# A change to a kernel

A Trainium2 kernel in raw Bass. Each change is traced through the code before it is run; then its result is given, and at the end why.

## The inputs

From the reference program:

~~~python
D_MODEL = 1024
BATCH = 1
SEQ = 256
DEPTH = 2
GRID_W = 64
CTX_LEN = 256
N_MIXERS = 4
Q_BLOCK = 128
ROPE_BASE = 10000.0
EPS = 1e-6
ADA_CHUNKS = 6
RET_HEADS = 4
RET_DK = D_MODEL // RET_HEADS
RET_DV = 2 * RET_DK
RET_CHUNK = 128
DIFF_HEADS = 8
DIFF_DH = D_MODEL // (2 * DIFF_HEADS)
DIFF_DV = 2 * DIFF_DH
NA_HEADS = 16
NA_DH = D_MODEL // NA_HEADS
NA_WIN_H = 8
NA_WIN_W = 16
MLA_HEADS = 16
MLA_Q_RANK = 256
MLA_KV_RANK = 128
MLA_NOPE = 64
MLA_ROPE = 32
MLA_V = 64
MLA_QK = MLA_NOPE + MLA_ROPE
FFN_HIDDEN = -(-8 * D_MODEL // (3 * 256)) * 256
N_MIXERS_2 = 2
D_FF = 4 * D_MODEL
CONV_WIDTH = 31
CONV_DIM = D_MODEL
MLSTM_INNER = 2 * D_MODEL
MLSTM_HEADS = 4
MLSTM_HEAD_DIM = MLSTM_INNER // MLSTM_HEADS
QKV_CONV_WIDTH = 5
CHUNK = 128
N_A = (DEPTH + 1) // 2
N_B = DEPTH // 2
ALPHA = (2 * DEPTH) ** 0.25
BETA = (8 * DEPTH) ** -0.25
LN_EPS = 1e-5
_drawn_inputs = setup_inputs
def setup_inputs(seed=0):
    out = dict(first_inputs(seed))
    for name, value in second_inputs(seed + 1).items():
        if name != "x":
            out[name + "_2"] = value
    return out
def setup_inputs(seed=0):
    import zlib
    import numpy as np
    out = dict(_drawn_inputs(seed))
    spreads = {}
    factors = {'ret_norm_g': 8.0,
     'diff_q_norm_g': 8.0,
     'diff_k_norm_g': 8.0,
     'diff_lambda': 8.0,
     'diff_subln_g': 24.052,
     'ada_b_2': 2.995,
     'conv_b_pw1_2': 8.0,
     'conv_b_dw_2': 8.0,
     'conv_ln_g_2': 35.719,
     'conv_ln_b_2': 41.824,
     'conv_b_pw2_2': 22.635,
     'ml_b_conv_2': 8.0,
     'ml_b_o_2': 26.115,
     'ml_gn_g_2': 28.546,
     'ml_skip_2': 28.586}
    for name, (base, spread) in spreads.items():
        noise = np.random.default_rng([zlib.crc32(name.encode()), seed]).standard_normal(out[name].shape)
        drawn = base * np.exp(spread * noise) if base else spread * noise
        out[name] = __import__('jax').numpy.asarray(drawn.astype(out[name].dtype))
    for name, factor in factors.items():
        out[name] = (out[name] * factor).astype(out[name].dtype)
    return out
~~~

## The kernel

This version passes the check below. Parts that the changes do not touch are left out, as marked.

~~~python
import math
from contextlib import ExitStack
import numpy as np
import concourse.bass as bass
from concourse import mybir
P = 128
D = 1024
LAT = 256
CTX = 256
TOK = LAT + CTX
DC = D // P
GRID_W = 64
# ... lines 13 to 70 left out
def program(nc, weights, ada, c_rows_d, x_t, ctx2_t, vecs_d, consts_d, ret_rope_d, ret_decay_d, diff_tab_d, lam_d,
# ... lines 72 to 77 left out
    MUL, ADD, SUB, MAX, MIN = ALU.mult, ALU.add, ALU.subtract, ALU.max, ALU.min
    ctx = ExitStack()
    with ctx:
# ... lines 81 to 88 left out
        H_AT, ARENA, TMP_AT, CONST_AT = 64 * K, 96 * K, 192 * K, 202 * K
# ... lines 90 to 110 left out
        QK = at("ret_qk_sb", [P, 16, TOK], ARENA)
# ... lines 112 to 189 left out
        def S(name):
            if name not in sems:
                sems[name] = ctx.enter_context(nc.semaphore(name))
            return sems[name]
# ... lines 194 to 203 left out
        def tmp(i, n=512):
            return TMP[:, 512 * i:512 * i + n]
# ... lines 206 to 280 left out
            load_phase("ret_out", 16, 32, AREA_B)
            sp.wait_ge(S("x_upd"), DC)
            sp.dma_start(x_spill, X[:, :, :]).then_inc(S("stored"), 16)
            sp.wait_ge(S("stored"), 32)
            sp.wait_ge(S("raw_done"), 2 * DC)
            rows_and_ada(48, 1, AREA_G)
            load_phase("ffn0_in", 32, 48, AREA_G)
            rows_and_ada(80, 3, AREA_G)
            load_phase("ffn0_in", 12, 80, AREA_G, at_tile=32)
            sp.wait_ge(S("tile_done"), FIRST["ffn0_out"])
            rows_and_ada(92, 3, AREA_B)
            sp.dma_start(X[:, :, :], x_spill).then_inc(S("x_back"), 16)
            load_phase("ffn0_out", 22, 92, AREA_B)
            load_phase("diff_qk")
            load_phase("diff_v")
            load_phase("diff_out")
            load_phase("ffn1_in")
            rows_and_ada(114, 3, AREA_E)
            load_phase("ffn1_out", 6, 114, AREA_E)
            load_phase("pw1")
            load_phase("pw2")
            rows_and_ada(120, 3, AREA_F)
            load_phase("mlp0a_in", 16, 120, AREA_F, goes_on=True)
            load_phase("mlp0a_out", 16, 136, AREA_F, goes_on=True)
            load_phase("mlp0b_in", 16, 152, AREA_F, goes_on=True)
            load_phase("mlp0b_out", 8, 168, AREA_F)
            for ph, _ in PHASES[PHASES.index(("up_x", 16)):]:
                load_phase(ph)
            sp.wait_ge(S("x_final"), DC)
            sp.dma_start(out_d, X[:, :, 0:LAT]).then_inc(S("stored"), 16)
            sp.wait_ge(S("stored"), 48)
        @block.gpsimd
        def _(pool):
            pool.dma_start(VECS[:, :], vecs_d).then_inc(S("vecs_in"), 16)
            pool.dma_start(X[:, :, :], x_t).then_inc(S("x_in"), 16)
            pool.dma_start(IDENT[:, :], consts_d[0]).then_inc(S("consts_in"), 16)
            pool.dma_start(ONES[:, :], consts_d[1]).then_inc(S("consts_in"), 16)
            pool.dma_start(ROPE[:, :, :, :], ret_rope_d).then_inc(S("consts_in"), 16)
            def lo_split(m, T):
                for c in range(DC):
                    pool.wait_ge(S("h_hi_done"), m * DC + c + 1)
                    pool.tensor_tensor(HLO[:, c, 0:T], hbuf(c, T), HHI[:, c, 0:T].bitcast(F32), SUB)\
                        .then_inc(S("h_lo_done"), 1)
            for n in range(LOOKAHEAD):
                pool.wait_ge(S("w_hi_done"), n + 1)
# ... lines 326 to 338 stand in the diff
                pool.wait_ge(S("dqk_rot"), u + 1)
                own(pool.tensor_tensor(dst, dst, D_COS, MUL))
                pool.wait_ge(S("dqk_sin"), u + 1)
                pool.tensor_tensor(dst, dst, DRT[:, u % 2, :], ADD).then_inc(S("dqk_rope"), 1)
            for h in range(DIFF_HEADS):
                pool.wait_ge(S("do_hi_done"), h + 1)
                pool.tensor_tensor(DOLO[:, h, :], DO[:, h, :], DOHI[:, h, :].bitcast(F32), SUB)\
                    .then_inc(S("do_lo_done"), 1)
            lo_split(3, LAT)
            pool.wait_ge(S("h_lo_done"), 3 * DC)
            pool.dma_start(X[:, :, LAT:TOK], ctx2_t).then_inc(S("ctx2_in"), 16)
            pool.wait_ge(S("tile_done"), FIRST["ffn1_out"] + COUNT["ffn1_out"])
            pool.memset(CIN[:, :, :], 0.0).then_inc(S("conv_zero"), 1)
            lo_split(4, TOK)
            for p in range(DC):
                if p >= 2:
                    pool.wait_ge(S("conv_acc_done"), p - 1)
                acc = CACCP[:, p % 2, :]
                for j in range(1, POOL_TAPS):
                    n = POOL_TAPS * p + j
                    pool.wait_ge(S("tap_done"), n + 1)
                    first = CTAP[:, (n - 1) % TAP_RING, :] if j == 1 else acc
                    own(pool.tensor_tensor(acc, first, CTAP[:, n % TAP_RING, :], ADD))
            def relu_lo(j, T):
                for n in range(2):
                    def tile(t, i, s, done=16 * (2 * j + n)):
                        pool.wait_ge(S("m_sq_done"), t + (done + 1))
                        pool.wait_ge(S("m_hi_done"), t + (done + 1))
                        pool.tensor_tensor(MLO[:, t, 0:T], tmp(s % 2, T), MHI[:, t, 0:T].bitcast(F32), SUB)\
                            .then_inc(S("mlp_free"), 1)
                    tiles(pool, 16, 8, tile)
            lo_split(5, TOK)
            relu_lo(0, TOK)
            lo_split(6, TOK)
            pool.dma_start(X[:, 0:3, LAT:TOK], w_gate_d).then_inc(S("ml_tables_in"), 16)
            pool.wait_ge(S("z_free"), 8 + MLC)
            pool.dma_start(z_spill, MZ[:, :, :]).then_inc(S("z_spilled"), 16)
            pool.wait_ge(S("z_spilled"), 16)
            pool.dma_start(BO[:, :], b_o_d).then_inc(S("ml_tables_in"), 16)
            pool.wait_ge(S("v_done"), 16)
            pool.dma_start(v_spill, MV[:, :, :]).then_inc(S("v_spilled"), 16)
            for g in range(4):
                pool.wait_ge(S("o_done"), 4 * (g + 1))
                pool.dma_start(o_spill[:, :, 1024 * g:1024 * (g + 1)], MOG[:, g % 2, :, :])\
# ... lines 383 to 403 left out
            lo_split(7, LAT)
            relu_lo(1, LAT)
        @block.tensor
        def _(pe):
# ... lines 408 to 421 left out
                    pe.wait_ge(S(free[s % kinds]), i * (body // kinds) + (granted + s // kinds + 1))
                    if upd0 is not None and isinstance(t, int) and t < 8:
                        pe.wait_ge(S("x_upd"), upd0 + t + 1)
                    for k in range(DC):
                        last = split_mm(PS[bank][:, 0:T], w(slot, k * P, P), (HHI[:, k, 0:T], HLO[:, k, 0:T]),
                                        k == 0, k == DC - 1)
                    last.then_inc(S("tile_done"), 1)
                for s in range(LOOKAHEAD):
                    pe.wait_ge(S("w_lo_done"), g0 + s + 1)
                    pe.wait_ge(S(free[s % kinds]), granted + s // kinds + 1)
                if upd0 is not None:
                    pe.wait_ge(S("x_upd"), upd0 + LOOKAHEAD)
                for k in range(DC):
                    pe.wait_ge(S("h_lo_done"), m * DC + k + 1)
                    for s in range(LOOKAHEAD):
                        last = split_mm(PS[s][:, 0:T], w((g0 + s) % SLOTS, k * P, P),
                                        (HHI[:, k, 0:T], HLO[:, k, 0:T]), k == 0, k == DC - 1)
                        if k == DC - 1:
                            last.then_inc(S("tile_done"), 1)
                for s in range(LOOKAHEAD, body):
                    tile(s, 0, s)
                n = COUNT[ph] // body
                if n > 2:
                    with pe.Fori(1, n) as i:
                        for s in range(body):
                            tile(i * body + s, i, s)
                for t in range(n * body if n > 2 else body, COUNT[ph]):
                    tile(t, t // body, t % body)
            def gemm_cols(ph, T, hi, lo, ready, ready_base, bank_left=None):
                g0, n = FIRST[ph], COUNT[ph]
                for k in range(n):
                    slot = (g0 + k) % SLOTS
                    pe.wait_ge(S("w_lo_done"), g0 + k + 1)
                    pe.wait_ge(S(ready), ready_base + k + 1)
                    for o in range(DC):
                        if k == 0 and bank_left is not None:
                            pe.wait_ge(S(bank_left[0]), bank_left[1] + o + 1)
                        last = split_mm(PS[o][:, 0:T], w(slot, o * P, P), (hi[:, k, 0:T], lo[:, k, 0:T]),
                                        k == 0, k == n - 1)
                        if k == n - 1 and o < DC - 1:
                            last.then_inc(S("bank_done"), 1)
                    last.then_inc(S("tile_done"), 1)
            def gemm_tokens(ph, group, n_k, hi, lo, n_t, bank0, first_wait):
                g0 = FIRST[ph] + group * n_k
# ... lines 466 to 476 stand in the diff
                                last.then_inc(S("bank_done"), 1)
                    last.then_inc(S("tile_done"), 1)
            def square_sums(q, T, bank):
                for c in range(DC):
                    pe.wait_ge(S("sq_done"), q * DC + c + 1)
                    mm(PS[bank][:, 0:T], ONES[:, :], tmp(3 + c % 2, T), start=c == 0, stop=c == DC - 1)\
                        .then_inc(S("sq_used"), 1)
            def feature_sums(z, T, ready, ready_base, bank):
                for c in range(DC):
                    pe.wait_ge(S(ready), ready_base + c + 1)
                    last = mm(PS[bank][:, 0:T], ONES[:, :], z[:, c, 0:T], start=c == 0, stop=c == DC - 1)
                last.then_inc(S("ln_sum_done"), 1)
            pe.wait_ge(S("consts_in"), 48)
            square_sums(0, TOK, 0)
# ... lines 491 to 500 stand in the diff
            gemm_rows("ret_g", TOK, 0, ["rg_free"])
            pe.wait_ge(S("rg_free"), 8 + 16)
            pe.wait_ge(S("qk_rope_done"), 16)
            for h in range(RET_HEADS):
                if h:
                    pe.wait_ge(S("att_done"), 3 * h)
                for b, (key0, q0) in enumerate(((0, 0), (LAT, 0), (LAT, LAT))):
                    for j in range(2):
                        for d in range(2):
                            last = mm(PS[b][:, j * LAT:(j + 1) * LAT],
                                      QK[:, 8 + 2 * h + d, key0 + j * P:key0 + (j + 1) * P],
                                      QK[:, 2 * h + d, q0:q0 + LAT], start=d == 0, stop=d == 1)
                    last.then_inc(S("score_done"), 1)
                def ret_values(t):
                    pe.wait_ge(S("att_done"), 3 * h + (2 if t < 2 else 3))
                    if h:
                        pe.wait_ge(S("on_done"), 4 * (h - 1) + t + 1)
                    i0 = (t % 2) * P
                    keys = ((0, 0), (1, 1), (2, 2), (3, 3)) if t < 2 else ((4, 2), (5, 3))
                    for n, (a, v) in enumerate(keys):
                        last = mm(PS[3 + t][:, :], ATT[:, a, i0:i0 + P], RV[:, v, 512 * h:512 * (h + 1)],
                                  start=n == 0, stop=n == len(keys) - 1)
                    last.then_inc(S("ret_o_done"), 1)
                for t in range(4):
                    ret_values(t)
                for t in range(4):
                    pe.wait_ge(S("on_done"), 4 * h + t + 1)
                    if h or t:
                        pe.wait_ge(S("ret_y_done"), 4 * h + t)
                    for f in range(4):
                        last = nc.tensor.transpose(PS[7][:, f * P:(f + 1) * P], ON[:, t % 2, f * P:(f + 1) * P],
                                                   IDENT[:, :])
                    last.then_inc(S("on_t_done"), 1)
            pe.wait_ge(S("ret_y_done"), 16)
            gemm_cols("ret_out", TOK, YHI, YLO, "ret_y_lo_done", 0)
            def ffn(layer, T, q, m, xbase, in_free):
                pe.wait_ge(S("x_upd"), xbase)
                square_sums(q, T, 0)
                pe.wait_ge(S("var_done"), q + 1)
                gemm_rows(f"ffn{layer}_in", T, m, in_free)
                for name in in_free:
                    pe.wait_ge(S(name), 4 + 22)
                fhi, flo = (FHI, FLO) if layer == 0 else (FHI1, FLO1)
                gemm_cols(f"ffn{layer}_out", T, fhi, flo, "f_lo_done", FFN_C * layer)
            ffn(0, TOK, 1, 1, 8, ["ffn0_a_free", "ffn0_g_free"])
# ... lines 546 to 552 stand in the diff
                    for a in range(LOOKAHEAD):
                        pe.wait_ge(S("w_lo_done"), g0 + a + 1)
                    for k in range(DC):
                        pe.wait_ge(S("h_lo_done"), 2 * DC + k + 1)
                        for a in range(LOOKAHEAD):
                            last = split_mm(PS[a][:, :], w((g0 + a) % SLOTS, k * P, P), (HHI[:, k, :], HLO[:, k, :]),
                                            k == 0, k == DC - 1)
                            if k == DC - 1:
                                last.then_inc(S("tile_done"), 1)
                elif LOOKAHEAD <= t < 16:
                    T = TOK if t < 8 else LAT
                    slot = (g0 + t) % SLOTS
                    pe.wait_ge(S("w_lo_done"), g0 + t + 1)
                    if t >= 4:
                        pe.wait_ge(S("dqk_raw"), t - 3)
                    for k in range(DC):
                        last = split_mm(PS[t % 4][:, 0:T], w(slot, k * P, P), (HHI[:, k, 0:T], HLO[:, k, 0:T]),
# ... lines 570 to 575 stand in the diff
                    if u >= 2:
                        pe.wait_ge(S("dqk_var"), u - 1)
                    mm(PS[4 + u % 2][:, 0:T], D_BLOCK, DSQ[:, u % 2, 0:T], start=True, stop=True)\
                        .then_inc(S("dqk_stat"), 1)
                u = t - 3
                if 0 <= u < 16:
                    pe.wait_ge(S("dqk_norm"), u + 1)
                    if u >= 2:
# ... lines 584 to 593 stand in the diff
                    if u >= 2:
                        pe.wait_ge(S("d_exp"), 2 * (u - 1))
                    for m in range(2):
                        part = slice(64 * m, 64 * (m + 1))
                        mm(PS[2 * (u % 2) + m][:, :], DQ[part, h, t * P:(t + 1) * P], DK[part, h, :],
                           start=True, stop=True).then_inc(S("d_score"), 1)
                a = u - 2
                if 0 <= a < 16:
                    pe.wait_ge(S("d_p"), a + 1)
                    if a >= 2:
                        pe.wait_ge(S("d_pt"), a - 1)
                    for c in range(4):
                        last = nc.tensor.transpose(PS[4 + a % 2][:, c * P:(c + 1) * P],
                                                   DP[:, a % 2, c * P:(c + 1) * P], IDENT[:, :])
                    last.then_inc(S("d_tr"), 1)
                b = u - 3
                if 0 <= b < 16:
                    h, t = b // 2, b % 2
                    pe.wait_ge(S("d_pt"), b + 1)
                    if h >= 2:
                        pe.wait_ge(S("d_ocopy"), h - 1)
                    for c in range(4):
                        last = mm(PS[6 + h % 2][:, t * P:(t + 1) * P], DV[:, c, h * P:(h + 1) * P],
                                  DPT[:, b % 2, c * P:(c + 1) * P], start=c == 0, stop=c == 3)
                    last.then_inc(S("d_pv"), 1)
            for h in range(DIFF_HEADS):
                pe.wait_ge(S("do_sq"), h + 1)
                if h >= 2:
                    pe.wait_ge(S("do_var"), h - 1)
                mm(PS[h % 2][:, 0:LAT], ONES[:, :], tmp(3 + h % 2, LAT), start=True, stop=True)\
                    .then_inc(S("do_stat"), 1)
            pe.wait_ge(S("do_var"), 8)
            gemm_cols("diff_out", LAT, DOHI, DOLO, "do_lo_done", 0)
            ffn(1, LAT, 3, 3, 24, ["ffn1_a_free", "ffn1_g_free"])
            pe.wait_ge(S("x_upd"), 32)
            gemm_rows("pw1", TOK, 4, ["pw1_gate_free", "pw1_a_free"], 16)
            pe.wait_ge(S("pw1_a_free"), 4 + 8)
            feature_sums(CZ, TOK, "conv_z_done", 0, 0)
            square_sums(4, TOK, 1)
            pe.wait_ge(S("var_done"), 5)
            gemm_cols("pw2", TOK, HHI, HLO, "cz_lo_done", 0)
            def mlp(j, T, q, m, xbase):
                feature_sums(X, T, "x_upd", xbase, 0)
                square_sums(q, T, 1)
                pe.wait_ge(S("var_done"), q + 1)
                for n, half in enumerate("ab"):
                    before = 24 * (2 * j + n)
                    gemm_rows(f"mlp{j}{half}_in", T, m, ["mlp_free"], granted=before, upd0=xbase + 8 if n else None)
                    gemm_cols(f"mlp{j}{half}_out", T, MHI, MLO, "mlp_free", before + 8,
                              ("m_relu_done", 16 * (2 * j + n) + 8))
                feature_sums(X, T, "x_upd", xbase + 16, 0)
                square_sums(q + 1, T, 1)
                pe.wait_ge(S("var_done"), q + 2)
            mlp(0, TOK, 5, 5, 32 + 0)
            gemm_rows("up_x", TOK, 6, ["up_free"])
            pe.wait_ge(S("up_free"), 8 + 16)
# ... lines 650 to 657 stand in the diff
            pe.wait_ge(S("ml_tables_in"), 32)
            def gate_part(part, f):
                return X[:, part, LAT + 16 * f:LAT + 16 * f + 16]
            for f in range(MLC + 1):
                if f < MLC:
                    if f >= 2:
                        pe.wait_ge(S("vt_done"), f - 1)
                    for t in range(4):
                        last = nc.tensor.transpose(PS[1 + f % 2][:, t * P:(t + 1) * P],
                                                   MV[:, t, f * P:(f + 1) * P], IDENT[:, :])
                    last.then_inc(S("vt_tr"), 1)
                if f:
                    pe.wait_ge(S("vt_done"), f)
# ... lines 671 to 680 stand in the diff
            def gemm_inner(ph, grp, x_base, kdone):
                g0 = FIRST[ph] + 16 * grp
                for k in range(MLC):
                    slot = (g0 + k) % SLOTS
                    pe.wait_ge(S("w_lo_done"), g0 + k + 1)
                    pe.wait_ge(S("xc_lo_done"), k + 1)
                    for o in range(DC):
                        last = split_mm(PS[o][:, :], w(slot, o * P, P), (XMHI[:, k, :], XMLO[:, k, :]),
                                        k == 0, k == MLC - 1)
                        if k == MLC - 1 and o < DC - 1:
                            last.then_inc(S("bank_done"), 1)
                    last.then_inc(S("tile_done"), 1)
                pe.wait_ge(S(kdone), 8 * (grp + 1))
            for grp in range(2):
                gemm_inner("ml_q", grp, 0, "q_done")
                for c in range(DC):
                    wg = gate_part(0, 8 * grp + c)
                    mm(PS[0][0:16, 0:LAT], wg, MQ[:, 8 * grp + c, :], start=c == 0, stop=c == DC - 1)\
                        .then_inc(S("gate_mm"), 1)
                for c in range(DC):
                    wg = gate_part(0, 8 * grp + c)
                    mm(PS[0][0:16, LAT:TOK], wg, MQC[:, c, :], start=c == 0, stop=c == DC - 1)\
                        .then_inc(S("gate_mm"), 1)
                pe.wait_ge(S("gate_acc"), 2 + grp)
            for grp in range(2):
                gemm_inner("ml_k", grp, 0, "k_done")
                for c in range(DC):
                    mm(PS[0][0:16, :], gate_part(1, 8 * grp + c), MK[:, 8 * grp + c, :], start=c == 0, stop=c == DC - 1)\
                        .then_inc(S("gate_mm"), 1)
                pe.wait_ge(S("gate_acc"), 4 + grp)
            def ml_scores(h):
                if h >= 2:
                    pe.wait_ge(S("ml_p"), 4 * (h - 1))
                for j in range(4):
                    for d in range(4):
                        last = mm(PS[2 * (h % 2) + j // 2][:, (j % 2) * LAT:(j % 2 + 1) * LAT],
                                  MK[:, 4 * h + d, j * P:(j + 1) * P], MQ[:, 4 * h + d, :],
                                  start=d == 0, stop=d == 3)
                last.then_inc(S("ml_scores_done"), 1)
            for g in range(2):
                mm(PS[4 + g][0:36, :], vec("gate_sel", 36 * g, 36)[0:16, :], tmp(4)[0:16, :], start=True, stop=True)\
                    .then_inc(S("gate_rows"), 1)
            for h in range(2):
                ml_scores(h)
# ... lines 725 to 781 left out
        def _(act):
# ... lines 783 to 885 left out
            for t in range(16 + 3):
                if t < 16:
# ... lines 888 to 895 left out
                    f(DRAWB[:, t % 4, 0:T], PS[t % 4][:, 0:T], ACT.Copy).then_inc(S("dqk_raw"), 1)
                u = t - 1
                if 0 <= u < 16:
                    T = TOK if u < 8 else LAT
                    act.wait_ge(S("dqk_var"), u + 1)
# ... lines 901 to 977 left out
            def mlp(j, T, q, m, ln):
                squares(q, T, X, "z_centered", ln * DC)
                h_hi(m, T)
                for n, half in enumerate("ab"):
                    ph, before, done = f"mlp{j}{half}_in", 24 * (2 * j + n), 16 * (2 * j + n)
# ... lines 983 to 990 left out
                    weights_only(f"mlp{j}{half}_out")
# ... lines 992 to 1022 left out
            for g in range(4):
# ... lines 1024 to 1028 left out
                for n in range(4):
                    t, half = n // 2, n % 2
                    o = MOG[:, g % 2, t, half * 512:(half + 1) * 512]
# ... lines 1032 to 1081 left out
        def _(dve):
# ... lines 1083 to 1133 left out
                    if normed:
                        dve.wait_ge(S("dve_own"), own.at - (n < DC))
                        src = hbuf(c)
                    for st, cols in streams(T):
                        last = V.tensor_scalar(hbuf(c)[:, cols], src[:, cols], scale(c, st), shift(c, st), MUL, ADD)
                    last.then_inc(S("raw_done"), 1)
            def mods(layer, first):
                return (lambda c, st: mod(layer, first + 1, c, st)), (lambda c, st: mod(layer, first, c, st))
            def residual(ph, T, layer, gate, x0):
                for o in range(DC):
                    bank_ready(dve, ph, o)
                    for st, cols in streams(T):
                        last = V.scalar_tensor_tensor(X[:, o, cols], PS[o][:, cols], mod(layer, gate, o, st),
                                                      X[:, o, cols], MUL, ADD)
                    last.then_inc(S("x_upd"), 1)
                dve.wait_ge(S("x_upd"), x0 + DC)
            def layer_norm(ln, q, T, z):
                dve.wait_ge(S("ln_sum_done"), ln + 1)
                own(V.tensor_scalar(tmp(2, T), PS[0][:, 0:T], 1.0 / D, None, MUL))
                for c in range(DC):
                    V.tensor_tensor(z[:, c, 0:T], z[:, c, 0:T], tmp(2, T), SUB).then_inc(S("z_centered"), 1)
                dve.wait_ge(S("z_centered"), DC * (ln + 1))
                variance(q, T, 1, LN_EPS)
            def log_sigmoid(q, x, a, e, u, l, t1, out):
                V.scalar_tensor_tensor(a, x, -1.0, x, MUL, MAX).then_inc(S("ls_abs"), 1)
                dve.wait_ge(S("ls_exp"), q + 1)
                V.tensor_scalar(u, e, 1.0, None, ADD).then_inc(S("ls_u"), 1)
                dve.wait_ge(S("ls_u"), q + 1)
                own(V.tensor_scalar(t1, u, -1.0, None, ADD))
                own(V.tensor_tensor(e, e, t1, SUB))
                own(V.reciprocal(t1, u))
                own(V.tensor_tensor(e, e, t1, MUL))
                dve.wait_ge(S("ls_ln"), q + 1)
                own(V.tensor_tensor(e, e, l, ADD))
                own(V.tensor_scalar(a, x, 0.0, None, MIN))
                own(V.tensor_tensor(out, a, e, SUB))
            dve.wait_ge(S("silu_c_done"), 1)
            for n in range(ADA_FIRST):
                dve.wait_ge(S(f"ada_first{n // 4}"), 16 * 4)
                own(ada_product(n, ADA_RAW[:, n, :], AREA_A))
                if n == 9:
                    variance(0, TOK, 0, EPS)
            dve.wait_ge(S("vecs_in"), 16)
            ada_finish(0, ADA_FIRST)
# ... lines 1178 to 1195 stand in the diff
                    lo_ahead("ret_v", 8 * grp + k, 8 * grp + k)
                    ada_tile(8 * grp + k, 0, 8 * grp + k, 16, 16, AREA_A)
                for b in range(0, 8, 2):
                    bank_ready(dve, "ret_v", b, grp)
                    V.tensor_copy(RV[:, b // 2, 1024 * grp:1024 * grp + 512], PS[b][:, :]).then_inc(S("v_free"), 1)
            dve.wait_ge(S("ada_used"), 32)
            ada_finish(ADA_FIRST, 48)
            def ret_gate(t, i, s):
                lo_ahead("ret_g", t, s)
                dve.wait_ge(S("rg_free"), t + 9)
                V.tensor_scalar(RG[:, t, :], RG[:, t, :], VECS[:, bass.ds(t + VEC["ret_norm_g"], 1)], None, MUL)\
# ... lines 1207 to 1212 stand in the diff
            for h in range(RET_HEADS):
                same, cross = DECAY_D[:, h % 2, 0, :], DECAY_D[:, h % 2, 1, :]
                dve.wait_ge(S("decay_exp"), h + 1)
                own(V.tensor_tensor(same, tmp(0), DECAY_E[:, 2, :], MUL))
                own(V.tensor_tensor(tmp(1), tmp(1), DECAY_E[:, 3, :], MUL))
                own(V.tensor_tensor(same, same, tmp(1), ADD))
                V.tensor_tensor(cross, tmp(2), tmp(3), ADD).then_inc(S("decay_used"), 1)
                dve.wait_ge(S("decay_used"), h + 1)
                if h:
                    dve.wait_ge(S("ret_o_done"), 4 * h)
                for b, decay in enumerate((same, cross, same)):
                    dve.wait_ge(S("score_done"), 3 * h + b + 1)
                    V.scalar_tensor_tensor(ATT[:, 2 * b:2 * b + 2, :].rearrange("p a n -> p (a n)"), PS[b][:, :],
                                           RET_DK ** -0.5, decay, MUL, MUL).then_inc(S("att_done"), 1)
                for t in range(4):
                    n, st = 4 * h + t, 16 * (t % 2)
                    dve.wait_ge(S("ret_o_done"), n + 1)
                    if n >= 2:
                        dve.wait_ge(S("on_done"), n - 1)
                    own(V.bn_stats(RSTAT[:, st:st + 6], PS[3 + t][:, :]))
                    own(V.bn_aggr(RSTAT[:, st + 6:st + 8], RSTAT[:, st:st + 6]))
                    V.tensor_scalar(RSTAT[:, st + 8:st + 9], RSTAT[:, st + 7:st + 8], EPS, None, ADD)\
                        .then_inc(S("ret_var"), 1)
                    dve.wait_ge(S("ret_std"), n + 1)
                    own(V.reciprocal(RSTAT[:, st + 10:st + 11], RSTAT[:, st + 9:st + 10]))
                    V.scalar_tensor_tensor(RSTAT[:, st + 11:st + 12], RSTAT[:, st + 6:st + 7], -1.0,
                                           RSTAT[:, st + 10:st + 11], MUL, MUL).then_inc(S("ret_nmr"), 1)
                for t in range(4):
                    dve.wait_ge(S("on_t_done"), 4 * h + t + 1)
                    y = RG[:, 4 * h:4 * h + 4, t * P:(t + 1) * P]
                    V.tensor_tensor(y, PS[7][:, :].rearrange("p (f n) -> p f n", f=4), y, MUL)\
                        .then_inc(S("ret_y_done"), 1)
            dve.wait_ge(S("ret_y_done"), 16)
            for c in range(16):
                dve.wait_ge(S("ret_y_hi_done"), c + 1)
                V.tensor_tensor(YLO[:, c, :], RG[:, c, :], YHI[:, c, :].bitcast(F32), SUB)\
                    .then_inc(S("ret_y_lo_done"), 1)
            rows_back(1)
            weights_only("ret_out", 16, 32, AREA_B)
            dve.wait_ge(S("ada_used"), 48)
            ada_finish(48, 64)
            residual("ret_out", TOK, 0, 2, 0)
            def ffn(layer, T, q, m, x0):
                variance(q, T, 0, EPS)
                modulate(m, T, *mods(layer, 3))
                ph = f"ffn{layer}_in"
                fhi, flo = (FHI, FLO) if layer == 0 else (FHI1, FLO1)
                def tile(t, i, s, t0=0):
                    lo_ahead(ph, t + t0, s + t0)
                    if layer == 0:
                        ada_tile(t, i, s, 8, 48 + t0, AREA_G)
                    if s % 2:
                        p = i * 4 + (s // 2 + t0 // 2)
                        raw = tmp(s // 2 % 2, T)
                        dve.wait_ge(S("tile_done"), t + (FIRST[ph] + t0 + 1))
                        dve.wait_ge(S(f"ffn{layer}_a_free"), p + 5)
                        V.tensor_tensor(raw, PS[s % 8][:, 0:T], tmp(3 + s // 2 % 2, T), MUL)\
                            .then_inc(S(f"ffn{layer}_g_free"), 1)
                        dve.wait_ge(S("f_hi_done"), p + (FFN_C * layer + 1))
                        V.tensor_tensor(flo[:, p, 0:T], raw, fhi[:, p, 0:T].bitcast(F32), SUB)\
                            .then_inc(S("f_lo_done"), 1)
                        dve.wait_ge(S("f_lo_done"), p + (FFN_C * layer + 1))
                if layer == 0:
                    rows_back(2)
                    tiles(dve, 32, 8, tile)
                    rows_back(3)
                    tiles(dve, 12, 8, lambda t, i, s: tile(t, i, s, 32))
                    rows_back(4)
                    weights_only("ffn0_out", 22, 92, AREA_B)
                    dve.wait_ge(S("ada_used"), 114)
                    ada_finish(64, 128)
                    dve.wait_ge(S("x_back"), 16)
                else:
                    tiles(dve, COUNT[ph], 8, tile)
                    rows_back(5)
                    weights_only("ffn1_out", 6, 114, AREA_E)
                    dve.wait_ge(S("ada_used"), 120)
                    ada_finish(128, 136)
                residual(f"ffn{layer}_out", T, layer, 5, x0)
# ... lines 1292 to 1301 stand in the diff
                    dve.wait_ge(S("dqk_stat"), u + 1)
                    if u >= 2:
                        dve.wait_ge(S("dqk_norm"), u - 1)
                    V.tensor_scalar(DRST[:, u % 2, 0:T], PS[4 + u % 2][:, 0:T], 1.0 / DIFF_DH, EPS, MUL, ADD)\
                        .then_inc(S("dqk_var"), 1)
                u = t - 2
                if 0 <= u < 16:
                    T = TOK if u < 8 else LAT
                    dst = DK[:, u, :] if u < 8 else DQ[:, u - 8, :]
                    dve.wait_ge(S("dqk_std"), u + 1)
                    own(V.reciprocal(DRST[:, u % 2, 0:T], DRST[:, u % 2, 0:T]))
                    dve.wait_ge(S("dqk_raw"), u + 1)
                    V.scalar_tensor_tensor(dst, DRAWB[:, u % 4, 0:T], vec("diff_k_g" if u < 8 else "diff_q_g"),
                                           DRST[:, u % 2, 0:T], MUL, MUL).then_inc(S("dqk_norm"), 1)
                u = t - 3
                if 0 <= u < 16:
                    dve.wait_ge(S("dqk_rot"), u + 1)
                    if u >= 2:
                        dve.wait_ge(S("dqk_rope"), u - 1)
                    V.tensor_tensor(DRT[:, u % 2, :], PS[6 + u % 2][:, 0:LAT], D_SIN, MUL).then_inc(S("dqk_sin"), 1)
            for k in range(8):
                lo_ahead("diff_v", k, k)
            for b in range(0, 8, 2):
                bank_ready(dve, "diff_v", b)
                V.tensor_copy(DV[:, b // 2, 0:512], PS[b][:, :]).then_inc(S("v_free"), 1)
            own(V.tensor_tensor(DLAM[:, 0:64], DLAM[:, 0:64], DLAM[:, 64:128], MUL))
            own(V.tensor_tensor(DLAM[:, 128:192], DLAM[:, 128:192], DLAM[:, 192:256], MUL))
            own(V.reduce_sum(DCOL[:, 2:3], DLAM[:, 0:64], AX.X))
            V.reduce_sum(DCOL[:, 3:4], DLAM[:, 128:192], AX.X).then_inc(S("lam_dot"), 1)
            own(V.tensor_scalar(DCOL[:, 1:2], vec("subln_g"), 1.0 - LAMBDA_INIT, None, MUL))
            dve.wait_ge(S("lam_exp"), 1)
            own(V.tensor_tensor(DCOL[:, 0:1], DCOL[:, 3:4], DCOL[:, 2:3], SUB))
            own(V.tensor_scalar(DCOL[:, 0:1], DCOL[:, 0:1], -LAMBDA_INIT, None, ADD))
            scale = DIFF_DH ** -0.5
            for u in range(16 + 3):
                if u < 16:
                    if u >= 2:
                        dve.wait_ge(S("d_exp"), 2 * (u - 1))
                    for m in range(2):
                        col = 4 + 2 * (u % 2) + m
                        dve.wait_ge(S("d_score"), 2 * u + m + 1)
                        own(V.reduce_max(DCOL[:, col + 12:col + 13], PS[2 * (u % 2) + m][:, :], AX.X))
                        V.tensor_scalar(DCOL[:, col:col + 1], DCOL[:, col + 12:col + 13], -scale, None, MUL)\
                            .then_inc(S("d_max"), 1)
                a = u - 1
# ... lines 1347 to 1459 left out
            def mlp(j, T, q, m, ln, x0):
                layer = 2 + j
                norm_modulate(ln, q, m, T, "ln1_g", "ln1_b", j, layer, 3, T)
                for n, half in enumerate("ab"):
                    ph, before, done = f"mlp{j}{half}_in", 24 * (2 * j + n), 16 * (2 * j + n)
# ... lines 1465 to 1479 left out
                    elif j == 0:
# ... lines 1481 to 1483 left out
                    else:
                        weights_only(f"mlp{j}{half}_out")
                    residual(f"mlp{j}{half}_out", T, layer, 5, x0 + 8 * n)
# ... lines 1487 to 1515 left out
            def conv_chunk(k):
# ... lines 1517 to 1522 left out
                for j in range(ML_TAPS):
# ... lines 1524 to 1526 left out
                    elif j < ML_TAPS - 1:
# ... lines 1528 to 1685 left out
def _constants():
# ... lines 1687 to 1704 left out
    rot = np.zeros((P, P), f32)
    for m in range(P):
        if m % 32 < 16:
            rot[m + 16, m] = -1.0
        else:
            rot[m - 16, m] = 1.0
    diff_tab = np.concatenate([np.cos(ang), np.sin(ang), block, rot], axis=1).astype(f32)
# ... lines 1712 to 1803 left out
~~~

## The check

Each version is built for the chip and then run in the instruction-level simulator with its race detector on. The run must end, and the outputs must be finite and agree with the reference within bounds. A version can fail by a data race, a semaphore race, a deadlock, NaN or inf, wrong values, a read of memory that it has not written, or a refusal by the build. The simulator fills memory that was never written with NaN and refuses most reads of bytes that still belong to an earlier tile. The race detector takes semaphore waits and drains, with what follows from them, as order. Queue order serves between TensorE's matmuls and transposes, except in the row-tile case below; on another engine it does not order a compute instruction's write after an earlier compute instruction's read, whatever the distance. It also counts as data races, when nothing orders them, two engines on one PSUM bank and 32-partition quadrant, reads included; two matmuls from different row tiles of one tiling mode into one bank and quadrant; and two Pool instructions in which different Q7 cores both read or both write the same 16 partitions, the cores being counted from each operand's start partition. A wait on an engine's compute instruction covers its earlier compute instructions. Most reads of SBUF or PSUM bytes last written under another tensor's name are refused, padding included.

## Change 1, to the kernel above

~~~diff
--- before.py
+++ after.py
@@ -326,13 +326,17 @@
                 pool.tensor_tensor(WLO[:, n, :], RAW[:, n, :], WHI[:, n, :].bitcast(F32), SUB)\
                     .then_inc(S("w_lo_done"), 1)
             lo_split(0, TOK)
+            for t in range(16):
+                pool.wait_ge(S("qk_free"), 8 + t + 1)
+                pool.tensor_tensor(QK[:, t, 0:LAT], QK[:, t, 0:LAT], tmp(4)[:, t % 2 * LAT:(t % 2 + 1) * LAT], ADD)\
+                    .then_inc(S("qk_rope_done"), 1)
             pool.wait_ge(S("tile_done"), FIRST["ret_g"] + COUNT["ret_g"])
             pool.dma_start(DECAY_E[:, :, :], ret_decay_d).then_inc(S("decay_in"), 16)
             lo_split(1, TOK)
-            lo_split(2, TOK)
             pool.wait_ge(S("tile_done"), FIRST["ffn0_out"] + COUNT["ffn0_out"])
             pool.dma_start(DTAB[:, :], diff_tab_d).then_inc(S("diff_tab_in"), 16)
             pool.dma_start(DLAM[:, :], lam_d).then_inc(S("diff_tab_in"), 16)
+            lo_split(2, TOK)
             own = Chain(pool, S("pool_own"))
             for u in range(16):
                 dst = DK[:, u, 0:LAT] if u < 8 else DQ[:, u - 8, :]
@@ -466,11 +470,11 @@
                 for k in range(n_k):
                     slot = (g0 + k) % SLOTS
                     pe.wait_ge(S("w_lo_done"), g0 + k + 1)
-                    if k == 0:
-                        first_wait()
                     for t in range(n_t):
                         tok = slice(t * P, (t + 1) * P)
                         for half in range(2):
+                            if k == 0:
+                                first_wait(2 * t + half)
                             last = split_mm(PS[bank0 + 2 * t + half][:, :], (hi[:, k, tok], lo[:, k, tok]),
                                             w(slot, half * 512, 512), k == 0, k == n_k - 1)
                             if k == n_k - 1 and (t, half) != (n_t - 1, 1):
@@ -491,10 +495,10 @@
             pe.wait_ge(S("var_done"), 1)
             gemm_rows("ret_qk", TOK, 0, ["qk_free"], 16)
             for grp in range(2):
-                def rv_free(grp=grp):
+                def rv_free(b, grp=grp):
                     if grp == 0:
-                        pe.wait_ge(S("qk_free"), 8 + 16)
-                    else:
+                        pe.wait_ge(S("qk_free"), 8 + 8 + b + 1)
+                    elif b == 0:
                         pe.wait_ge(S("v_free"), 8)
                 gemm_tokens("ret_v", grp, 8, HHI, HLO, 4, 0, rv_free)
             pe.wait_ge(S("v_free"), 16)
@@ -546,7 +550,6 @@
             pe.wait_ge(S("x_upd"), 16)
             square_sums(2, TOK, 0)
             pe.wait_ge(S("var_done"), 3)
-            pe.wait_ge(S("diff_tab_in"), 32)
             g0 = FIRST["diff_qk"]
             for t in range(16 + 3):
                 if t == 0:
@@ -570,6 +573,8 @@
                                         k == 0, k == DC - 1)
                     last.then_inc(S("tile_done"), 1)
                 u = t - 1
+                if u == 0:
+                    pe.wait_ge(S("diff_tab_in"), 32)
                 if 0 <= u < 16:
                     T = TOK if u < 8 else LAT
                     pe.wait_ge(S("dqk_sq"), u + 1)
@@ -584,10 +589,16 @@
                         pe.wait_ge(S("dqk_sin"), u - 1)
                     src = DK[:, u, 0:LAT] if u < 8 else DQ[:, u - 8, :]
                     mm(PS[6 + u % 2][:, 0:LAT], D_ROT, src, start=True, stop=True).then_inc(S("dqk_rot"), 1)
-            def dv_free():
-                pe.wait_ge(S("dqk_rope"), 16)
+            def dv_free(b):
+                if b < 4:
+                    pe.wait_ge(S("dqk_raw"), 12 + b + 1)
+                elif b < 6:
+                    pe.wait_ge(S("dqk_var"), 14 + b - 4 + 1)
+                else:
+                    pe.wait_ge(S("dqk_sin"), 14 + b - 6 + 1)
             gemm_tokens("diff_v", 0, 8, HHI, HLO, 4, 0, dv_free)
             pe.wait_ge(S("v_free"), 24)
+            pe.wait_ge(S("dqk_rope"), 16)
             for u in range(16 + 3):
                 if u < 16:
                     h, t = u // 2, u % 2
@@ -650,8 +661,8 @@
             gemm_rows("up_z", LAT, 6, ["z_free"])
             pe.wait_ge(S("z_free"), 8 + 16)
             for grp in range(2):
-                def mv_free(grp=grp):
-                    if grp:
+                def mv_free(b, grp=grp):
+                    if grp and b == 0:
                         pe.wait_ge(S("v_done"), 8)
                 gemm_tokens("ml_v", grp, 16, XMHI, XMLO, 4, 0, mv_free)
             pe.wait_ge(S("v_done"), 16)
@@ -671,10 +682,10 @@
                     last = mm(PS[0][0:16, :], gate_part(2, f - 1), tmp((f - 1) % 2), start=f == 1, stop=f == MLC)
                     last.then_inc(S("gate_mm"), 1)
             for grp in range(4):
-                def mo_free(grp=grp):
-                    if grp == 0:
+                def mo_free(b, grp=grp):
+                    if b == 0 and grp == 0:
                         pe.wait_ge(S("gate_acc"), 1)
-                    elif grp >= 2:
+                    elif b == 0 and grp >= 2:
                         pe.wait_ge(S("o_add"), 4 * (grp - 1))
                 gemm_tokens("ml_o", grp, 16, XMHI, XMLO, 2, 4 * (grp % 2), mo_free)
             pe.wait_ge(S("o_add"), 16)
@@ -1178,18 +1189,17 @@
             dve.wait_ge(S("x_in"), 16)
             modulate(0, TOK, *mods(0, 0))
             dve.wait_ge(S("consts_in"), 48)
-            rot = tmp(4, LAT)
             for t in range(16):
                 lo_ahead("ret_qk", t, t)
+                rot = tmp(4)[:, t % 2 * LAT:(t % 2 + 1) * LAT]
+                if t >= 2:
+                    dve.wait_ge(S("qk_rope_done"), t - 1)
                 dve.wait_ge(S("tile_done"), FIRST["ret_qk"] + t + 1)
                 ps, par = PS[t % 8], t % 2
                 V.tensor_tensor(QK[:, t, 0:LAT], ps[:, 0:LAT], ROPE[:, 0, par, :], MUL)
                 V.tensor_tensor(rot[0:64, :], ps[64:128, 0:LAT], ROPE[64:128, 1, par, :], MUL)
                 V.tensor_tensor(rot[64:128, :], ps[0:64, 0:LAT], ROPE[0:64, 1, par, :], MUL)
                 V.tensor_copy(QK[:, t, LAT:TOK], ps[:, LAT:TOK]).then_inc(S("qk_free"), 1)
-                dve.wait_ge(S("qk_free"), 8 + t + 1)
-                V.tensor_tensor(QK[:, t, 0:LAT], QK[:, t, 0:LAT], rot, ADD).then_inc(S("qk_rope_done"), 1)
-                dve.wait_ge(S("qk_rope_done"), t + 1)
                 ada_tile(t, 0, t, 16, 0, AREA_A)
             for grp in range(2):
                 for k in range(8):
@@ -1207,6 +1217,7 @@
                     .then_inc(S("rg_scaled"), 1)
             tiles(dve, 16, 8, ret_gate)
             dve.wait_ge(S("rg_scaled"), 16)
+            dve.wait_ge(S("qk_rope_done"), 16)
             log_sigmoid(0, vec("decay", 0, 8), *LS_RET, LG[:, :])
             dve.sem_inc(S("log_gamma_done"), 1)
             dve.wait_ge(S("decay_in"), 16)
@@ -1292,10 +1303,11 @@
             ffn(0, TOK, 1, 1, 8)
             variance(2, TOK, 0, EPS)
             modulate(2, TOK, *mods(1, 0))
-            dve.wait_ge(S("diff_tab_in"), 32)
             for t in range(16 + 3):
                 if t < 16:
                     lo_ahead("diff_qk", t, t)
+                if t == 1:
+                    dve.wait_ge(S("diff_tab_in"), 32)
                 u = t - 1
                 if 0 <= u < 16:
                     T = TOK if u < 8 else LAT
~~~

### Trace

1. Hunks in order.
   - Pool gains 16 rope adds on `QK[:, t, 0:LAT]` and the halves of `tmp(4)`. It waits on `qk_free` and increments `qk_rope_done`.
   - `lo_split(2, TOK)` moves behind the DMAs into DTAB and DLAM.
   - `gemm_tokens` calls `first_wait(2 * t + half)` per bank at k == 0.
   - `rv_free` waits per bank.
   - PE's `diff_tab_in` wait moves to t = 1 of the diff loop.
   - `dv_free` waits per bank (`dqk_raw`, `dqk_var`, `dqk_sin`), and `dqk_rope` 16 moves behind diff_v.
   - `mv_free` and `mo_free` take b.
   - DVE's rope part alternates two halves of `tmp(4)`, loses its own add and its two waits, and later gains `qk_rope_done` 16 before `log_sigmoid`.
   - DVE's `diff_tab_in` wait moves to t == 1.

2. Rope adds, data in. For t = 0 Pool waits for `qk_free` ≥ 9. The count starts from 8 granted: `gemm_rows` needs t+1, and PE's final wait is 8+16. The ninth increment is DVE's `tensor_copy` of tile 0. A wait on it covers the MUL into QK and both rot writes before it. At t = 7 the bound is 16, at t = 15 it is 24. Each is met by exactly the copy of that tile. The sources are QK and TMP, under those names. Columns LAT:TOK are not touched by Pool.

3. Rope adds, buffer reuse. DVE at t = 2 waits for `qk_rope_done` ≥ 1, so add 0 has finished reading half 0. t = 3 needs 2, for half 1. t = 15 needs 14, the count after add 13, which used half 1. The wait also orders DVE's second rot write after its first through Pool. Half 1 (columns 256:512 of `tmp(4)`) is newly written by rot. The earlier squares there were read by PE's `square_sums(0, ...)`, and `tile_done` of ret_qk comes after those matmuls, so the DVE wait on it closes that side.

4. Legality. Pool's operands are fp32 SBUF, 128 partitions from partition 0, with no PSUM. The Trainium skill's GPSIMD page gives core k partitions 16k to 16k+15. Consecutive adds keep each core on its own partitions. The output equals in0 exactly, element for element.

5. Can DVE and Pool block each other? Pool reaches the adds after `lo_split(0, TOK)`, which needs only the hi parts. PE's ret_qk needs those lo parts before any tile exists. Pool add t needs DVE copy t, and DVE tile t needs add t-2. The cycle is never closed.

6. Who relied on DVE's removed waits? PE has `qk_rope_done` 16 before the scores, so QK is complete. Does anything rewrite `tmp(4)` while add 14 or 15 is still pending? DVE's `ret_gate` does not touch `tmp(4)`. `log_sigmoid` comes after the new wait for 16. ACT's decay tables go to `tmp(0)` to `tmp(3)` and should follow `log_gamma_done`. The ACT part of ret_g is left out; DVE rescales RG in place after `rg_free`, which points to ACT writing RG directly. The insides of `ada_tile` are left out too.

7. `gemm_tokens` for ret_v, grp 0. Bank b last held ret_qk tile 8+b. The wait is 8+8+b+1: b = 0 needs 17 (copy 8), b = 3 needs 20 (copy 11), b = 7 needs 24 (copy 15). DVE's three other reads of the bank precede the copy and are covered. PE may now write bank 0 while DVE reads bank 7; these are different banks. For grp 1, b == 0 comes first and waits for `v_free` 8, before any other bank. After that PE still waits for `v_free` 16.

8. `mv_free`: grp 0 needs nothing after the `z_free` wait. grp 1 waits for `v_done` 8 at b = 0. `mo_free`: n_t = 2 gives b = 0..3, with b = 0 first; grp 0 waits for `gate_acc` 1, grp 2 for `o_add` 4, grp 3 for `o_add` 8. The bounds are as before, and all printed callers accept one argument. Whether lines 725 to 781 hold another caller is not visible.

9. diff_v banks. Tiles 12..15 of diff_qk sit in banks 0..3; `dqk_raw` 13..16 is the same counter PE uses for reuse (`t - 3` at t ≥ 4). Bank 4 held stat u = 14, whose reader increments `dqk_var` to 15; b = 4 asks 15, b = 5 asks 16. Bank 6 held rot 14, read by the `D_SIN` product; b = 6 asks `dqk_sin` 15 and b = 7 asks 16. All are exact. None of these increments needs diff_v; DVE's last one needs `dqk_rope` 14, which Pool gives from norm, rot and sin.

10. `dqk_rope` 16 is now later. The scores read DK and DQ after it, so they see the roped values. What of DV? DVE and ACT may now copy into DV while Pool still handles u = 15, reading DRT and D_COS and writing DQ. That is a race only if DV shares bytes with those. The addresses are left out. By a rough count from the printed uses, DCOL left aside, DK 16, DQ 8, DV 16, DP 4, DPT 4, DO, DOHI and DOLO 24, DTAB 3, DLAM 1, DRAWB 8, DSQ 4, DRST 4 and DRT 2 KiB make 94 KiB in a 96 KiB arena. Disjoint placement of these is possible, and nothing printed shows an overlap.

11. The table DMAs go earlier. They still wait for every ffn0_out tile, so FHI and FLO readers are done. Before, `h_hi_done` 24 also put them after DVE's `ada_tile` reads of AREA_B and `modulate(2, ...)`. Could DTAB lie in AREA_B? SP loads AREA_B only in ret_out and once ffn0_in has finished, when h is dead. That fits the 32 KiB from H_AT to ARENA, where HHI and HLO live. DTAB must coexist with h through diff_qk, so it should not lie there. Where hbuf lies is left out.

12. Table readers. PE's first D_BLOCK matmul is u = 0 at t = 1, right after the moved wait for 32. D_ROT is later on PE. Pool's D_COS use follows `dqk_rot`, which comes from PE after its wait. DVE's D_SIN and DLAM reads come after its wait at t == 1. PE at t = 0 needs `h_lo_done` 17..24, which Pool now supplies after issuing two DMAs; those need only ffn0_out tiles, so no cycle arises. PE waits for the lo parts explicitly.

13. Weighing. Every printed counter matches its bank or half, and no cycle appears. The riskiest new access is Pool's read of `tmp(4)` against DVE's next rot write, closed by `dve.wait_ge(S("qk_rope_done"), t - 1)`. The remaining risk is an overlap in the address plan (DV with DRT, DTAB with hbuf) or a hidden `tmp(4)` user. It would surface as a data race. The forecast is that the version passes.

Verdict before the run: it passes the check (chance of passing: 80 in 100).

### Result

The version passed the check.

## Why change 1 passed

A near version failed with a data race:

~~~text
RaceCondition: Single-core race (core 0)
WRITE(tmp_55) without proper synchronization with prior op READ(tmp_55) which is Pool instruction #36, but this WRITE is only synchronized with Pool instructions through #35.
Prior Instruction I-2086 :  PL TensorTensor wait:S[qk_free]>=23 out=[dt.float32@ret_qk_sb_78_set+7168:[[8192, 128], [1, 256]]] in=[dt.float32@ret_qk_sb_78_set+7168:[[8192, 128], [1, 256]], dt.float32@tmp_55_set+2048:[[2560, 128], [1, 256]]] op=AluOpType.add  update:S[qk_rope_done]++1
[cut]
~~~

From that version to this one:

~~~diff
--- before.py
+++ after.py
@@ -599,4 +599,5 @@
             gemm_tokens("diff_v", 0, 8, HHI, HLO, 4, 0, dv_free)
             pe.wait_ge(S("v_free"), 24)
+            pe.wait_ge(S("dqk_rope"), 16)
             for u in range(16 + 3):
                 if u < 16:
@@ -682,8 +683,8 @@
                     last.then_inc(S("gate_mm"), 1)
             for grp in range(4):
-                def mo_free(grp=grp):
-                    if grp == 0:
+                def mo_free(b, grp=grp):
+                    if b == 0 and grp == 0:
                         pe.wait_ge(S("gate_acc"), 1)
-                    elif grp >= 2:
+                    elif b == 0 and grp >= 2:
                         pe.wait_ge(S("o_add"), 4 * (grp - 1))
                 gemm_tokens("ml_o", grp, 16, XMHI, XMLO, 2, 4 * (grp % 2), mo_free)
@@ -1217,4 +1218,5 @@
             tiles(dve, 16, 8, ret_gate)
             dve.wait_ge(S("rg_scaled"), 16)
+            dve.wait_ge(S("qk_rope_done"), 16)
             log_sigmoid(0, vec("decay", 0, 8), *LS_RET, LG[:, :])
             dve.sem_inc(S("log_gamma_done"), 1)
@@ -1302,8 +1304,9 @@
             variance(2, TOK, 0, EPS)
             modulate(2, TOK, *mods(1, 0))
-            dve.wait_ge(S("diff_tab_in"), 32)
             for t in range(16 + 3):
                 if t < 16:
                     lo_ahead("diff_qk", t, t)
+                if t == 1:
+                    dve.wait_ge(S("diff_tab_in"), 32)
                 u = t - 1
                 if 0 <= u < 16:
~~~

The weakest place is the tail of the moved rope add. Pool now reads both halves of `tmp(4)`, and inside the loop DVE's only guard is `dve.wait_ge(S("qk_rope_done"), t - 1)`. Its last bound, at t = 15, is 14, so adds 14 and 15 may still be reading when DVE leaves the loop.

The near version shows this. Its Pool read waits for `qk_free` ≥ 23, which is 8 + 14 + 1. QK offset 7168 is 14 × 512, and TMP offset 2048 is half 0 of `tmp(4)`. So the read is add 14 (#36), while the write was ordered only through #35, add 13. That matches the loop's bound of 14.

Of the lines that differ, only `dve.wait_ge(S("qk_rope_done"), 16)` orders later DVE work, and ACT work behind `log_gamma_done`, after adds 14 and 15. The writer is cut from the message. Likely it is `log_sigmoid` through `LS_RET`, whose address is left out.

The deciding rule comes from the check: another engine's write after a read needs a semaphore wait, and a wait on an engine's compute instruction covers its earlier compute instructions. Within the loop the counts are exact. The per-bank PE waits also match the last reader of each bank, such as 8 + 8 + b + 1 for copy 8 + b.

The trace in hindsight. The forecast was right. Step 6 decided it: it asked who rewrites `tmp(4)` while add 14 or 15 is pending and closed that with the wait for 16. Step 3 rightly closed the loop itself. Step 13 named the loop's wait as the key line; that line holds for the rot writes, but the near version broke in the tail it does not reach.

Steps 6 (`ada_tile`, ACT's part), 8 (other callers), 10 and 11 (placement of DV and DTAB) rested on left-out lines. The pass settles these doubts for the simulated run; nothing was run on a chip.

To carry over. When an operation on a rotating buffer moves to another engine, check the in-loop reuse wait and then the exit: a wait of t - 1 leaves the last two reads open, so the next writer of those bytes after the loop needs a wait that covers them, such as one for the full count.
